# A change to a kernel

A Trainium2 kernel in raw Bass. Each change is traced through the code before it is run; then its result is given, and at the end why.

## The inputs

From the reference program:

~~~python
D_MODEL = 1024
BATCH = 1
SEQ = 256
DEPTH = 2
N_EVEN = (DEPTH + 1) // 2
N_ODD = DEPTH // 2
N_SUB = 3
RMS_EPS = 1e-6
FFN_RES = 0.5
D_FF = ((8 * D_MODEL // 3 + 127) // 128) * 128
POOL_WINDOWS = (2, 4, 8, 16)
POOL_GROUPS = len(POOL_WINDOWS)
POOL_DIM = D_MODEL // 2
POOL_GROUP_DIM = POOL_DIM // POOL_GROUPS
D_SSM = D_MODEL
SSD_HEADDIM = 64
SSD_HEADS = D_SSM // SSD_HEADDIM
SSD_GROUPS = 2
D_STATE = 128
CONV_K = 4
CONV_DIM = D_SSM + 2 * SSD_GROUPS * D_STATE
SSD_CHUNK = 128
IN_AB = POOL_DIM + D_SSM + CONV_DIM + SSD_HEADS
OUT_AB = POOL_DIM + D_SSM
MLA_HEADS = 16
QK_NOPE = 64
QK_ROPE = 32
V_DIM = 64
Q_LORA = 768
KV_LORA = 256
IN_MLA = Q_LORA + KV_LORA + QK_ROPE
ROPE_THETA = 10000.0
Q_BLOCK = 128
DEPTH_2 = 1
MEM_LEN = 256
HEAD_DIM = 64
N_HEADS = D_MODEL // HEAD_DIM
N_KV_GROUPS = 4
HEADS_PER_GROUP = N_HEADS // N_KV_GROUPS
CMP_BLOCK = 32
CMP_STRIDE = 16
SEL_BLOCK = 64
SEL_TOP_N = 16
WINDOW = 512
SEL_Q_CHUNK = 16
CONV_CH = D_MODEL
CONV_WIDTH = 31
def setup_inputs(seed=0):
    out = dict(first_inputs(seed))
    for name, value in second_inputs(seed + 1).items():
        if name != "x":
            out[name + "_2"] = value
    return out
def setup_inputs(seed=0):
    import zlib
    import numpy as np
    out = dict(_drawn_inputs(seed))
    spreads = {}
    factors = {'pool_scale': 6.117,
     'ssd_conv_b': 7.591,
     'ssd_d': 8.0,
     'ssd_norm_g': 4.305,
     'mla_q_norm_g': 8.0,
     'mla_kv_norm_g': 8.0,
     'norm_mix_g_2': 6.385,
     'conv_dw_b_2': 11.392,
     'conv_ln_g_2': 23.351,
     'conv_ln_b_2': 21.917,
     'cmp_pos_2': 3.568,
     'norm_x_g_2': 168.146,
     'norm_ffn_g_2': 11.502,
     'final_norm_g_2': 22.836}
    for name, (base, spread) in spreads.items():
        noise = np.random.default_rng([zlib.crc32(name.encode()), seed]).standard_normal(out[name].shape)
        drawn = base * np.exp(spread * noise) if base else spread * noise
        out[name] = __import__('jax').numpy.asarray(drawn.astype(out[name].dtype))
    for name, factor in factors.items():
        out[name] = (out[name] * factor).astype(out[name].dtype)
    return out
~~~

## The kernel

This version passes the check below. Parts that the changes do not touch are left out, as marked.

~~~python
from contextlib import ExitStack
import math
import numpy as np
import concourse.bass as bass
from concourse import mybir
F32 = mybir.dt.float32
F32R = mybir.dt.float32r
I32 = mybir.dt.int32
ALU = mybir.AluOpType
ACT = mybir.ActivationFunctionType
AX = mybir.AxisListType.X
P = 128
D = 1024
L = 256
QT = L // P
KT = D // P
FF = 2816
FT = FF // P
FG = FT // 2
EPS = 1e-6
NEG = -1e30
BLK = 1024
RING = 6
MODC = 512
N_MOD = 2 * 9 * D // MODC
HEADS = 16
# ... lines 27 to 41 left out
SML, NSML = offsets(SMALL)
# ... lines 43 to 45 left out
def build(nc, a):
    n_stream = N_BLOCKS
    ctx = ExitStack()
    with ctx:
        def sb(name, shape, dt=F32):
            return ctx.enter_context(nc.sbuf_tensor(name, shape, dt))
        def sem(name):
            return ctx.enter_context(nc.semaphore(name))
# ... lines 54 to 56 left out
            def up(self, by=1):
                self.n += by
                return by
# ... lines 60 to 67 left out
        g_hi = sb("g_hi", [P, 2, L], F32R)
        g_lo = sb("g_lo", [P, 2, L], F32R)
        cols = sb("cols", [P, NCOL])
        small = sb("small", [P, NSML])
        cst = sb("cst", [P, NCST])
        modc = sb("modc", [P, 144])
        sg = sb("sg", [P, 8])
        grow = sb("grow", [P, D])
        cb = sb("cb", [P, KT, 32])
        biasc = sb("biasc", [P, QT, 16, HEADS])
# ... lines 78 to 84 stand in the diff
        def col(name, i=0, n=1):
            return cols[:, COL[name][0] + i:COL[name][0] + i + n]
        def cs(name, lo=0, hi=None, rows=P):
            s, e = CST[name]
            return cst[0:rows, s + lo:(e if hi is None else s + hi)]
        def sm(name, lo=0, hi=None, rows=slice(0, P)):
            s, e = SML[name]
            return small[rows, s + lo:(e if hi is None else s + hi)]
        def ar(at, *shape, parts=slice(0, P)):
            n = int(np.prod(shape))
            assert at + n <= AW, (at, shape)
            v = arena[parts, at:at + n]
# ... lines 97 to 99 left out
                return v.rearrange("p (a b c) -> p a b c", b=shape[1], c=shape[2])
            return v
        ident = cs("ident")
# ... lines 103 to 109 stand in the diff
        diag_made, row_summed, row_kept = sem("gate_diagonal_made"), sem("gate_row_summed"), sem("gate_row_kept")
# ... lines 111 to 116 stand in the diff
        def split_hi(act, h):
            s = h % RING
            act.wait_ge(landed[s], 16 * (h // RING + 1))
            if h >= RING:
                act.wait_ge(used, h - (RING - 1))
            E.activation(w_hi[:, s, :], raw[:, s, :], ACT.Copy).then_inc(hi_done, 1)
        def split_lo(dve, h):
            s = h % RING
# ... lines 125 to 128 left out
        def next_split():
# ... lines 130 to 134 left out
            def _(act):
                split_hi(act, h)
            @block.vector
            def _(dve):
                split_lo(dve, h)
            for work in meanwhile:
                work()
        owed = [0]
        def pay_splits():
            while owed[0]:
                owed[0] -= 1
                next_split()
# ... lines 147 to 152 stand in the diff
                    sp.wait_ge(lo_done, i * RING + (s - RING + 1))
                    sp.dma_start(raw[:, s, :], a["stream"][bass.ds(i * RING + s, 1), :, :]
                                 .rearrange("a p n -> p (a n)")).then_inc(landed[s], 16)
            for h in range(n_stream // RING * RING, n_stream):
                sp.wait_ge(lo_done, h - RING + 1)
                sp.dma_start(raw[:, h % RING, :], a["stream"][h, :, :]).then_inc(landed[h % RING], 16)
        oh = ar(0, 512, parts=slice(0, 33))
        ohd = ar(512, 512, parts=slice(0, 32))
        relx = ar(1024, 16, parts=slice(0, 33))
        @block.gpsimd
        def _(pool):
# ... lines 164 to 191 stand in the diff
            dve.wait_ge(mod_used, c * 2 + 2)
            if not first:
                dve.wait_ge(mod_cols, c)
            VE.tensor_copy(modp, ps[6][:, :]).then_inc(mod_kept, 1)
        def mod_turn(pe, c, first=False):
            pe.wait_ge(mod_kept, c + 1)
            if not first:
                pe.wait_ge(mod_added, c)
            for j in range(4):
                last = TE.matmul(ps[7][:, j:j + 1], modp[:, j * P:(j + 1) * P], cs("sel"), start=True, stop=True)
            last.then_inc(mod_cols, 1)
        def mod_add(dve, c):
            dve.wait_ge(mod_cols, c + 1)
            sl = slice(c * 4, c * 4 + 4) if isinstance(c, int) else bass.ds(c * 4, 4)
            bl = slice(COL["mod_b"][0] + c * 4, COL["mod_b"][0] + c * 4 + 4) if isinstance(c, int) \
                else bass.ds(c * 4 + COL["mod_b"][0], 4)
# ... lines 208 to 215 stand in the diff
        def _(dve):
            dve.wait_ge(A.sem, A.n)
            VE.tensor_copy(cb[:, :, :], st[:, 0:8].unsqueeze(2).to_broadcast([P, KT, 32])).then_inc(V.sem, V.up())
        def bias_tables():
            @block.tensor
            def _(pe):
                pe.wait_ge(V.sem, V.n)
                pe.wait_ge(G.sem, G.n)
                pe.wait_ge(inputs.sem, inputs.n)
                TE.matmul(ps[0][0:16, :], relx, oh, start=True, stop=True).then_inc(T.sem, T.up())
                for q in range(QT):
# ... lines 227 to 263 stand in the diff
                    dve.wait_ge(first_in.sem, first_in.n)
                mod_keep(dve, c, first=c == 0)
            @block.tensor
            def _(pe):
                mod_turn(pe, c, first=c == 0)
# ... lines 269 to 307 stand in the diff
                @block.scalar
                def _(act):
                    act.wait_ge(V.sem, V.n)
                    act.wait_ge(A.sem, A.n)
                    for q in range(QT):
                        for s, (b, e) in enumerate(segs):
                            E.activation(dst(q)[:, b:e], src(q)[:, b:e], ACT.Square,
                                           accum_out=st[:, q * n + s:q * n + s + 1]).then_inc(A.sem, A.up())
                @block.vector
                def _(dve):
                    dve.wait_ge(A.sem, A.n)
                    for q in range(QT):
                        for s, (b, e) in enumerate(segs):
                            i = q * n + s
                            VE.tensor_scalar(st[:, 8 + i:9 + i], st[:, i:i + 1], 1.0 / (e - b), EPS,
                                               ALU.mult, ALU.add).then_inc(V.sem, V.up())
                @block.gpsimd
                def _(pool):
                    pool.wait_ge(V.sem, V.n)
                    GE.tensor_tensor(st[:, 16:16 + 2 * n], st[:, 8:8 + 2 * n],
                                       st[:, 60:61].to_broadcast([P, 2 * n]), ALU.pow).then_inc(G.sem, G.up())
                @block.vector
                def _(dve):
                    dve.wait_ge(G.sem, G.n)
                    for q in range(QT):
                        for s, (b, e) in enumerate(segs):
                            i = q * n + s
                            VE.tensor_scalar(dst(q)[:, b:e], src(q)[:, b:e], st[:, 16 + i:17 + i], None, ALU.mult).then_inc(V.sem, V.up())
                        for f in range(2):
                            src_ready[q, f] = V.n
                src = dst
            def pair_slot(kt):
                return (tmp if kt < 4 else act_s)[:, (kt // 2) % 2, :]
            entry = (V.n, A.n)
# ... lines 342 to 345 left out
            def transpose_tile(kt):
                @block.tensor
# ... lines 348 to 353 stand in the diff
                    if kt >= 4 and prior % 2 == 1:
                        pe.wait_ge(A.sem, emptied[prior])
                    for q in range(QT):
                        pe.wait_ge(V.sem, src_ready[q, kt // 4])
                        last = TE.transpose(bank_of(kt)[:, q * P:(q + 1) * P], src(q)[:, kt * P:(kt + 1) * P], ident)
                    last.then_inc(T.sem, T.up())
                turned_at[kt] = T.n
            def empty_tile(kt):
                bank, slot = bank_of(kt)[:, 0:L], pair_slot(kt)[:, (kt % 2) * L:(kt % 2 + 1) * L]
                if kt % 2 == 0:
                    @block.vector
# ... lines 365 to 370 stand in the diff
                            VE.tensor_scalar(slot, bank, scale(kt), None, ALU.mult).then_inc(V.sem, V.up())
                        else:
                            VE.tensor_scalar(slot, bank, scale(kt), shift(kt), ALU.mult, ALU.add).then_inc(V.sem, V.up())
                    emptied[kt] = V.n
                else:
                    @block.scalar
                    def _(act):
                        act.wait_ge(T.sem, turned_at[kt])
                        act.wait_ge(V.sem, entry[0])
                        if scale is None:
                            E.activation(slot, bank, ACT.Copy).then_inc(A.sem, A.up())
                        elif shift is None:
                            E.activation(slot, bank, ACT.Copy, scale=scale(kt)).then_inc(A.sem, A.up())
                        else:
                            E.activation(slot, bank, ACT.Identity, scale=scale(kt), bias=shift(kt)).then_inc(A.sem, A.up())
# ... lines 386 to 390 left out
                def _(act):
                    act.wait_ge(V.sem, emptied[kt])
                    act.wait_ge(A.sem, emptied[kt + 1])
                    E.activation(hi2, src2, ACT.Copy).then_inc(A.sem, A.up())
# ... lines 395 to 400 left out
                def _(dve):
                    dve.wait_ge(A.sem, hi_step[kt])
                    VE.tensor_tensor(lo2, src2, hi2.bitcast(F32), ALU.subtract).then_inc(V.sem, V.up())
# ... lines 404 to 417 left out
            def _(act):
                act.wait_ge(V.sem, V.n)
                act.wait_ge(T.sem, T.n)
                act.wait_ge(used, blocks["pe"])
                E.activation(t_hi[:, kt:kt + n, :].rearrange("p a b -> p (a b)"), src, ACT.Copy).then_inc(A.sem, A.up())
            @block.vector
            def _(dve):
                dve.wait_ge(A.sem, A.n)
                VE.tensor_tensor(t_lo[:, kt:kt + n, :].rearrange("p a b -> p (a b)"), src,
                                   t_hi[:, kt:kt + n, :].rearrange("p a b -> p (a b)").bitcast(F32), ALU.subtract).then_inc(V.sem, V.up())
# ... lines 428 to 459 left out
        def rows_product(n_kt, width, kt0=0, kind=None, put_off=False, chained=False):
# ... lines 461 to 507 left out
                    def _(pe):
                        gate_products(pe)
                    @block.scalar
                    def _(act):
                        gate_keep(act, kind)
# ... lines 513 to 536 left out
            def _(act):
                act.wait_ge(T.sem, T.n)
                act.wait_ge(used, blocks["pe"])
                act.wait_ge(V.sem, V.n)
                E.activation(tmp[0:n, 0, 0:L], bank[0:n, 0:L], ACT.Copy).then_inc(A.sem, A.up())
# ... lines 542 to 556 left out
            def _(pe):
                pe.wait_ge(A.sem, A.n)
                for q in range(QT):
                    last = TE.transpose(bank[:, q * n:(q + 1) * n], tmp[0:n, 0, q * P:(q + 1) * P], ident[0:n, 0:n])
                last.then_inc(T.sem, T.up())
# ... lines 562 to 593 left out
        def mod_first(c):
# ... lines 595 to 601 left out
        def ffn(call, n_mod, mod0, residual):
# ... lines 603 to 609 left out
            def pe_body(pe, i, first, last_body, mod):
# ... lines 611 to 631 left out
                if last_body:
                    for q in range(QT):
                        qs = slice(q * P, (q + 1) * P)
                        for t in range(2):
# ... lines 636 to 639 left out
                            for f in range(2):
                                fs = slice(f * 512, (f + 1) * 512)
# ... lines 642 to 651 left out
                for t in range(2):
# ... lines 653 to 655 left out
                    for q in range(QT):
                        qs = slice(q * P, (q + 1) * P)
                        for f in range(2):
                            fs = slice(f * 512, (f + 1) * 512)
# ... lines 660 to 687 left out
            def act_body(act, i, static, mod, more):
# ... lines 689 to 722 left out
            def emit(lo, hi, mod_of):
                loop = hi - lo > 1
                @block.tensor
                def _(pe):
# ... lines 727 to 729 left out
                    if loop:
                        with pe.Fori(lo, hi) as i:
                            pe_body(pe, i, False, False, mod_of(i))
                    else:
                        pe_body(pe, lo, lo == 0, lo == FG - 1, mod_of(lo))
                @block.scalar
                def _(act):
                    if loop:
                        with act.Fori(lo, hi) as i:
# ... lines 739 to 745 stand in the diff
                        with dve.Fori(lo, hi) as i:
                            dve_body(dve, i, False, mod_of(i))
                    else:
                        dve_body(dve, lo, True, mod_of(lo))
# ... lines 750 to 753 left out
            if n_mod:
# ... lines 755 to 779 left out
        def add_residual(kind):
            for q in range(QT):
                @block.vector
                def _(dve):
# ... lines 784 to 795 left out
                    for f in range(2):
                        fs = slice(f * 512, (f + 1) * 512)
                        if kind is not None:
                            dve.wait_ge(V.sem, V.n - 1)
                            VE.tensor_tensor(x[:, q, fs], x[:, q, fs], product[:, f, :], ALU.add).then_inc(V.sem, V.up())
# ... lines 801 to 808 stand in the diff
                def _(dve):
                    dve.wait_ge(T.sem, T.n)
                    dve.wait_ge(used, blocks["pe"])
                    dve.wait_ge(A.sem, A.n)
                    dve.wait_ge(mod_added, (max(sh, sc) + 8) // 4)
# ... lines 814 to 828 stand in the diff
        zt = ar(7268, QT, D)
        xdt, xde = ar(0, QT, D), ar(2048, D)
# ... lines 831 to 835 left out
        flat = {id(v): ar(s0 + 32 * k, 32) for k, v in enumerate((dtr, dtm, dte, dtu, dtv, adt, acs, eacs))}
# ... lines 837 to 841 left out
        def _(pool):
            pool.wait_ge(T.sem, T.n)
            pool.wait_ge(used, blocks["pe"])
            GE.memset(xb[:, :, 0:3], 0.0).then_inc(G.sem, G.up())
            GE.memset(up[:, :, 0:16], 0.0).then_inc(G.sem, G.up())
        def step_sizes():
            narrow_turn(16, ps[7])
            @block.vector
            def _(dve):
                dve.wait_ge(T.sem, T.n)
                dve.wait_ge(used, blocks["pe"])
                for q in range(QT):
                    VE.tensor_tensor(dtr[:, q, :], ps[7][:, q * 16:(q + 1) * 16], rowv[:, 0:16], ALU.add).then_inc(V.sem, V.up())
# ... lines 855 to 860 left out
            def _(act):
                act.wait_ge(V.sem, V.n)
                E.activation(dte, dtu, ACT.Exp).then_inc(A.sem, A.up())
                E.activation(alog, rowv[:, 16:32], ACT.Exp).then_inc(A.sem, A.up())
            @block.vector
            def _(dve):
                dve.wait_ge(A.sem, A.n)
                VE.tensor_scalar(dtu, dte, 1.0, None, ALU.add).then_inc(V.sem, V.up())
            @block.scalar
            def _(act):
                act.wait_ge(V.sem, V.n)
                E.activation(dtv, dtu, ACT.Ln).then_inc(A.sem, A.up())
# ... lines 873 to 887 left out
        def evac_xbc(pair, bank):
            dst = xb[:, 2 * pair:2 * pair + 2, 3:259] if pair < 6 else up[:, 2 * pair - 12:2 * pair - 10, 16:272]
            @block.scalar
            def _(act):
                act.wait_ge(T.sem, T.n)
                act.wait_ge(used, blocks["pe"])
                act.wait_ge(V.sem, V.n)
                E.activation(dst, bank[:, :].rearrange("p (a b) -> p a b", b=L), ACT.Copy).then_inc(A.sem, A.up())
# ... lines 896 to 898 left out
            def _(dve):
                dve.wait_ge(A.sem, A.n)
                dve.wait_ge(G.sem, G.n)
                for k in range(4):
                    for tl in (2 * pair, 2 * pair + 1):
# ... lines 904 to 906 left out
                        else:
                            VE.scalar_tensor_tensor(out=xc[:, tl, :], in0=xb[:, tl, k:k + L],
                                                      scalar=col("conv_w", 12 * k + tl), in1=xc[:, tl, :],
                                                      op0=ALU.mult, op1=ALU.add).then_inc(V.sem, V.up())
# ... lines 911 to 913 left out
            def _(act):
                act.wait_ge(V.sem, V.n)
                E.activation(xc[:, 2 * pair:2 * pair + 2, :], xc[:, 2 * pair:2 * pair + 2, :], ACT.Silu).then_inc(A.sem, A.up())
# ... lines 917 to 923 left out
        def window_step():
# ... lines 925 to 927 left out
            def _(dve):
                if step == 0:
                    dve.wait_ge(A.sem, A.n)
                    dve.wait_ge(G.sem, G.n)
                if step < 7:
                    dve.wait_ge(V.sem, V.n)
                for g, win in enumerate(windows):
# ... lines 935 to 937 left out
                    if step < 4 and w_ < win:
                        cur = up[:, g, :] if step == 0 else win_buf[g][1 - step % 2]
                        VE.tensor_tensor(win_buf[g][step % 2][:, 2 * w_:272], cur[:, 2 * w_:272],
                                           cur[:, w_:272 - w_], ALU.add).then_inc(V.sem, V.up())
                    elif step == 4:
                        VE.tensor_scalar(out[:, 16:272], total[:, 16:272], 1.0 / win, None, ALU.mult).then_inc(V.sem, V.up())
                    elif step == 5:
# ... lines 945 to 950 stand in the diff
        while win_at[0] < 7:
            window_step()
# ... lines 953 to 957 left out
        def _(pe):
            pe.wait_ge(V.sem, V.n)
            for c in range(QT):
# ... lines 961 to 966 stand in the diff
        @block.vector
        def _(dve):
# ... lines 969 to 974 left out
            for g in range(4):
                VE.tensor_scalar(tmp[:, g // 2, (g % 2) * L:(g % 2 + 1) * L],
                                   ps[4 + g // 2][:, (g % 2) * L:(g % 2 + 1) * L], col("pool_scale", g), None, ALU.mult).then_inc(V.sem, V.up())
# ... lines 978 to 996 left out
                def _(act):
                    act.wait_ge(V.sem, V.n)
                    E.activation(dend, dend, ACT.Exp).then_inc(A.sem, A.up())
                    E.activation(eacs, acs, ACT.Exp).then_inc(A.sem, A.up())
            if n % 2 == 0 and n < 4:
                @block.vector
                def _(dve):
                    dve.wait_ge(T.sem, T.n)
                    dve.wait_ge(used, blocks["pe"])
                    VE.tensor_copy(xs[:, q, t0 * P:(t0 + 4) * P], bank[:, :]).then_inc(V.sem, V.up())
# ... lines 1007 to 1070 left out
            def _(act):
                act.wait_ge(V.sem, less_at[n])
                E.activation(decay[:, n % 2, :], decay[:, n % 2, :], ACT.Exp).then_inc(A.sem, A.up())
# ... lines 1074 to 1076 left out
        for n in range(-1, 8):
# ... lines 1078 to 1083 left out
                def _(pe):
                    for g_ in range(2):
                        last = TE.matmul(ps[4 + g_][:, :], xc[:, 10 + g_, P:2 * P], state[:, g_ * 512:(g_ + 1) * 512],
                                         start=True, stop=True)
                    last.then_inc(T.sem, T.up())
# ... lines 1089 to 1108 left out
            def _(dve):
# ... lines 1110 to 1121 left out
                if n in (4, 5):
                    dve.wait_ge(V.sem, gone_at[n])
                    VE.tensor_tensor(ys[:, 1, gs], ys[:, 1, gs], act_s[:, n % 2, :], ALU.add).then_inc(V.sem, V.up())
                    dve.wait_ge(T.sem, y_at[3])
                    VE.tensor_tensor(ys[:, 0, gs], ys[:, 0, gs], ps[n % 2][:, :], ALU.add).then_inc(V.sem, V.up())
# ... lines 1127 to 1131 left out
        def _(dve):
            dve.wait_ge(V.sem, V.n)
            for g in range(2):
                dve.wait_ge(T.sem, y_at[5 + 2 * g])
                VE.tensor_tensor(ys[:, 1, g * 512:(g + 1) * 512], ys[:, 1, g * 512:(g + 1) * 512], ps[2 + g][:, :],
                                   ALU.add).then_inc(V.sem, V.up())
            for g in range(2):
                dve.wait_ge(V.sem, V.n - 1)
                VE.tensor_tensor(ys[:, 1, g * 512:(g + 1) * 512], ys[:, 1, g * 512:(g + 1) * 512],
                                   zt[:, 1, g * 512:(g + 1) * 512], ALU.mult).then_inc(V.sem, V.up())
        turn(lambda q: ys[:, q, :], KT, [(0, 512), (512, 1024)], lambda k: col("ssd_norm", k), None,
# ... lines 1143 to 1154 stand in the diff
                at.append(at[-1] + P * len(kts))
            width = at[-1]
            prep_done, prep_free, exp_done, sc_free, pt_done, pt_evac, out_done = {}, {}, {}, {}, {}, {}, {}
            s_used, pv_done = {}, {}
            start = (V.n, A.n)
            for step in range(n + 3):
                h = step
                if prepare is not None and h < n:
                    prepare(h, prep_done, prep_free, start)
                h = step - 1
                if 0 <= h < n:
# ... lines 1166 to 1180 left out
                    def _(dve):
                        dve.wait_ge(T.sem, prep_free[h])
                        if bias is None:
                            VE.tensor_scalar(sl, bank[:, 0:width], scale, None, ALU.mult).then_inc(V.sem, V.up())
# ... lines 1185 to 1214 left out
                    def _(act):
                        act.wait_ge(T.sem, s_used[h])
                        E.activation(tmp[:, h % 2, 0:width], pbank[:, 0:width], ACT.Copy).then_inc(A.sem, A.up())
                        pt_evac[h] = A.n
# ... lines 1219 to 1253 left out
        def _(dve):
# ... lines 1255 to 1257 left out
            TWO_PI = 2 * math.pi
            parts, rest = [], TWO_PI
# ... lines 1260 to 1284 left out
        def _(act):
            act.wait_ge(V.sem, V.n)
            E.activation(sinr, ang, ACT.Sin).then_inc(A.sem, A.up())
            E.activation(cosr, rnd, ACT.Sin).then_inc(A.sem, A.up())
# ... lines 1289 to 1301 left out
        rows_product(KT, D, put_off=True)
# ... lines 1303 to 1322 left out
        rows_product(6, D, put_off=True)
# ... lines 1324 to 1332 left out
        def _(dve):
            dve.wait_ge(A.sem, A.n)
            for q in range(QT):
                q3 = qm[:, q, :].rearrange("p (h d) -> p h d", d=96)
                rope(dve, None, q3[:, :, 64:96], q, HEADS, q3[:, :, 64:80], q3[:, :, 80:96])
        for part in range(2):
            rows_product(2, D, kt0=6, chained=True, put_off=True)
            def keep_kv(q):
                for f in range(2):
                    src = ps[2 * q + f][:, :].rearrange("p (h d) -> p h d", d=P)
# ... lines 1343 to 1378 left out
        rows_product(KT, D, kind=(mod_at(1, 5), 1.0), put_off=True)
# ... lines 1380 to 1382 left out
        def norm_rows(gain):
            @block.gpsimd
            def _(pool):
                pool.wait_ge(V.sem, V.n)
                pool.dma_start(grow[:, :], a[gain][0:1, :].to_broadcast([P, D])).then_inc(later.sem, later.up(16))
            for q in range(QT):
                @block.scalar
                def _(act):
# ... lines 1391 to 1393 left out
                    for f in range(2):
                        fs = slice(f * 512, (f + 1) * 512)
                        act.wait_ge(V.sem, x_ready[q, f])
                        E.activation(ar(XN, QT, D)[:, q, fs], x[:, q, fs], ACT.Square, scale=1.0 / 32,
                                       accum_out=st[:, 2 * q + f:2 * q + f + 1]).then_inc(A.sem, A.up())
# ... lines 1399 to 1406 left out
                def _(dve):
                    dve.wait_ge(G.sem, G.n)
                    dve.wait_ge(later.sem, later.n)
                    for f in range(2):
                        fs = slice(f * 512, (f + 1) * 512)
# ... lines 1412 to 1450 left out
            def _(act):
                act.wait_ge(T.sem, T.n)
                act.wait_ge(used, blocks["pe"])
                act.wait_ge(V.sem, cin_step.get(pair - 2, cin_at))
                E.activation(s, bank[:, L:2 * L], ACT.Sigmoid).then_inc(A.sem, A.up())
            @block.vector
            def _(dve):
                dve.wait_ge(A.sem, A.n)
                VE.tensor_tensor(cin[:, pair, 30:286], bank[:, 0:L], s, ALU.mult).then_inc(V.sem, V.up())
# ... lines 1460 to 1463 left out
                def _(act):
                    act.wait_ge(T.sem, T.n)
                    act.wait_ge(used, blocks["pe"])
                    E.activation(gates[:, :, :].rearrange("p a b -> p (a b)"), ps[7][:, 0:96], ACT.Sigmoid).then_inc(A.sem, A.up())
# ... lines 1468 to 1486 left out
        def _(pool):
            pool.wait_ge(V.sem, V.n)
            pool.wait_ge(A.sem, A.n)
            GE.memset(act_s[:, :, :], 0.0).then_inc(G.sem, G.up())
        def evac_cmp_in(pair, bank):
            b3 = bank[:, :].rearrange("p (a b) -> p a b", b=L)
            dst = cmp_in[pair]
            @block.scalar
            def _(act):
                act.wait_ge(T.sem, T.n)
                act.wait_ge(used, blocks["pe"])
                for half in range(2):
                    src = b3[64 * half:64 * half + 64]
# ... lines 1500 to 1516 left out
                def _(act):
                    act.wait_ge(T.sem, T.n)
                    act.wait_ge(used, blocks["pe"])
                    E.activation(dst[:, 2 * pair:2 * pair + 2, :].rearrange("p a b -> p (a b)"), bank[:, :],
                                   ACT.Copy).then_inc(A.sem, A.up())
# ... lines 1522 to 1526 left out
        for kind in range(2):
            src = cmp_in[kind]
# ... lines 1529 to 1573 left out
        for which in range(2):
# ... lines 1575 to 1589 left out
        for _i in range(5):
# ... lines 1591 to 1596 left out
        rows_product(KT, D, chained=True, put_off=True)
# ... lines 1598 to 1621 left out
        def _(act):
            act.wait_ge(V.sem, V.n)
            E.activation(square, cv, ACT.Square).then_inc(A.sem, A.up())
# ... lines 1625 to 1650 left out
        def _(act):
            act.wait_ge(V.sem, V.n)
            E.activation(pn, pn, ACT.Exp).then_inc(A.sem, A.up())
# ... lines 1654 to 1669 left out
            def _(dve):
                dve.wait_ge(T.sem, T.n)
                dve.wait_ge(used, blocks["pe"])
                VE.tensor_scalar(rstd, ps[7][:, 0:L], 1.0 / D, EPS, ALU.mult, ALU.add).then_inc(V.sem, V.up())
            @block.scalar
            def _(act):
                act.wait_ge(V.sem, V.n)
                E.activation(rstd, rstd, ACT.Sqrt).then_inc(A.sem, A.up())
            @block.vector
            def _(dve):
                dve.wait_ge(A.sem, A.n)
                VE.reciprocal(rstd, rstd).then_inc(V.sem, V.up())
                dve.wait_ge(V.sem, V.n)
                VE.tensor_tensor(cv, cv, rstd.unsqueeze(1).to_broadcast([P, KT, L]), ALU.mult).then_inc(V.sem, V.up())
            @block.scalar
            def _(act):
                act.wait_ge(V.sem, V.n)
                for k in range(KT):
                    E.activation(cv[:, k, :], cv[:, k, :], ACT.Silu, scale=col("ln_g", k), bias=col("ln_b", k)).then_inc(A.sem, A.up())
# ... lines 1689 to 1697 left out
            def _(act):
                act.wait_ge(T.sem, T.n)
                act.wait_ge(used, blocks["pe"])
                act.wait_ge(V.sem, V.n)
                E.activation(tmp[:, 1, :], ps[6][:, :], ACT.Copy).then_inc(A.sem, A.up())
# ... lines 1703 to 1725 left out
        rows_product(KT, D, chained=True)
# ... lines 1727 to 1742 left out
        def _(dve):
# ... lines 1744 to 1746 left out
            for q in range(QT):
                for f in range(2):
                    fs = slice(f * 512, (f + 1) * 512)
# ... lines 1750 to 1766 left out
        def _(dve):
            dve.wait_ge(biasld.sem, biasld.n)
# ... lines 1769 to 1788 left out
        rows_product(KT, D, put_off=True)
        kx, vx, qx, ox = ar(2048, KT, L), ar(4096, QT, D), ar(6144, KT, L), ar(8192, QT, D)
        @block.tensor
        def _(pe):
            pe.wait_ge(later.sem, later.n)
# ... lines 1794 to 1797 left out
        rows_product(KT, D, put_off=True)
# ... lines 1799 to 1811 left out
        rows_product(KT, D, put_off=True)
# ... lines 1813 to 1817 left out
        def _(sp):
            sp.wait_ge(V.sem, V.n)
            sp.dma_start(a["out"].rearrange("(q p) d -> p q d", p=P), x[:, :, :]).then_inc(stored.sem, stored.up(16))
            sp.wait_ge(stored.sem, stored.n)
# ... lines 1822 to 1841 left out
def pack_stream(i):
    ab, mi, w = i["ab_w_in"][0], i["mla_w_in"][0], i["w_in_2"][0]
    uq, ukv, xkv = i["mla_w_uq"][0], i["mla_w_ukv"][0], i["xkv_w_2"][0]
    parts = [
# ... lines 1846 to 1879 left out
def pack_small(i):
# ... lines 1881 to 1884 left out
    relb = np.concatenate([i["rel_bias_2"], np.zeros((96, 16), f)], axis=0)
# ... lines 1886 to 1937 left out
~~~

## The check

Each version is built for the chip and then run in the instruction-level simulator with its race detector on. The run must end, and the outputs must be finite and agree with the reference within bounds. A version can fail by a data race, a semaphore race, a deadlock, NaN or inf, wrong values, a read of memory that it has not written, or a refusal by the build. The simulator fills memory that was never written with NaN and refuses most reads of bytes that still belong to an earlier tile.

## Change 1, to the kernel above

~~~diff
--- before.py
+++ after.py
@@ -78,7 +78,8 @@
         st = sb("st", [P, 64])
         rowv = sb("rowv", [P, 48])
         posi = sb("posi", [P, QT], I32)
-        AW = 16448
+        u_keep = sb("u_keep", [16, 384])
+        AW = 16464
         arena = sb("arena", [P, AW])
         ps = [ctx.enter_context(nc.psum_tensor(f"ps{i}", [P, 512], F32)) for i in range(8)]
         u_dram = nc.dram_tensor("u_scratch", [HEADS, P, 384], F32, kind="Internal").ap()
@@ -103,7 +104,7 @@
         V, A, T, G = Count("vector_steps"), Count("scalar_steps"), Count("tensor_steps"), Count("pool_steps")
         landed = [sem(f"block_landed{i}") for i in range(RING)]
         hi_done, lo_done, used = sem("block_hi_done"), sem("block_lo_done"), sem("block_used")
-        mod_landed = [sem("mod_landed0"), sem("mod_landed1")]
+        mod_landed = [[sem(f"mod_landed{pair}{half}") for half in range(2)] for pair in range(3)]
         mod_used = sem("mod_half_used")
         gated, gate_hi, gate_lo = sem("hidden_gated"), sem("hidden_hi_done"), sem("hidden_lo_done")
         silu_done = sem("silu_done")
@@ -111,6 +112,7 @@
         mod_kept, mod_cols, mod_added = sem("mod_kept"), sem("mod_columns"), sem("mod_added")
         inputs, later, scratch, stored = Count("inputs_landed"), Count("rows_landed"), Count("scratch_stored"), Count("output_stored")
         biasld, first_in = Count("bias_landed"), Count("columns_and_constants_landed")
+        small_in = Count("small_weights_landed")
         block = ctx.enter_context(nc.Block())
         E, VE, TE, GE = nc.scalar, nc.vector, nc.tensor, nc.gpsimd
         blocks = {"pe": 0, "hi": 0, "lo": 0}
@@ -147,6 +149,8 @@
         @block.sync
         def _(sp):
             for s in range(RING):
+                if s == 2:
+                    sp.wait_ge(mod_landed[0][1], 32)
                 sp.dma_start(raw[:, s, :], a["stream"][s, :, :]).then_inc(landed[s], 16)
             with sp.Fori(1, n_stream // RING) as i:
                 for s in range(RING):
@@ -164,28 +168,41 @@
             for dst, src in ((cols[:, :], a["cols"]), (cst[:, :], a["const"])):
                 pool.dma_start(dst, src).then_inc(first_in.sem, first_in.up(16))
             for dst, src in ((x[:, :, :], a["x"].rearrange("(q p) d -> p q d", p=P)),
-                             (small[:, :], a["small"]), (rowv[:, :], a["rows"][0:1, :].to_broadcast([P, 48])),
+                             (rowv[:, :], a["rows"][0:1, :].to_broadcast([P, 48])),
                              (posi[:, :], a["positions"]), (oh, a["onehot"][:, 0:512]), (ohd, a["onehot"][0:32, 512:1024]),
                              (relx[0:32, :], a["small"][0:32, SML["relb"][0]:SML["relb"][1]])):
                 pool.dma_start(dst, src).then_inc(inputs.sem, inputs.up(16))
+            pool.dma_start(small[:, :], a["small"]).then_inc(small_in.sem, small_in.up(16))
             GE.memset(relx[32:33, :], NEG).then_inc(G.sem, G.up())
             pool.wait_ge(G.sem, G.n)
             GE.memset(st[:, 60:62], -0.5).then_inc(G.sem, G.up())
-        mraw = ar(2048, 2, 4, MODC)
-        modp = ar(6144, MODC)
-        def mod_load(act, half, c, first=False):
-            if not first:
+        PRE = 4
+        modp = ar(1616, MODC)
+        mraw = [[ar(2128 + (2 * pair + half) * 4 * MODC, 4, MODC) for half in range(2)] for pair in range(3)]
+        def mod_pair(c):
+            return c % 3 if isinstance(c, int) and c < PRE else 1
+        def mod_load(act, half, c, extra=0):
+            if isinstance(c, int) and c < 3:
+                pass
+            elif isinstance(c, int) and c <= PRE:
+                act.wait_ge(mod_used, max((c - 3) * 2 + half + 1, extra))
+            else:
                 act.wait_ge(mod_used, c * 2 + (half - 1))
-            act.dma_start(mraw[:, half, :, :], (a["mod_w"][c, half, :, :] if isinstance(c, int) else
+            pair = mod_pair(c)
+            act.dma_start(mraw[pair][half], (a["mod_w"][c, half, :, :] if isinstance(c, int) else
                           a["mod_w"][bass.ds(c, 1), half, :, :].rearrange("a p n -> p (a n)"))
-                          .rearrange("p (t n) -> p t n", t=4)).then_inc(mod_landed[half], 16)
+                          .rearrange("p (t n) -> p t n", t=4)).then_inc(mod_landed[pair][half], 16)
+        def mod_landings(c):
+            if isinstance(c, int) and c < PRE:
+                return 16 * (c // 3 + 1)
+            return c * 16 - 16 * (PRE - 2)
         def mod_products(pe, c, first=False):
             for half in range(2):
-                pe.wait_ge(mod_landed[half], c * 16 + 16)
+                pe.wait_ge(mod_landed[mod_pair(c)][half], mod_landings(c))
                 if half == 0 and not first:
                     pe.wait_ge(mod_kept, c)
                 for t in range(4):
-                    last = TE.matmul(ps[6][32 * t:32 * t + 32, :], cb[:, half * 4 + t, :], mraw[:, half, t, :],
+                    last = TE.matmul(ps[6][32 * t:32 * t + 32, :], cb[:, half * 4 + t, :], mraw[mod_pair(c)][half][:, t, :],
                                      start=(half == 0), stop=(half == 1), tile_position=(0, 32 * t))
                 last.then_inc(mod_used, 1)
         def mod_keep(dve, c, first=False):
@@ -208,8 +225,9 @@
             VE.tensor_tensor(modc[:, sl], ps[7][:, 0:4], cols[:, bl], ALU.add).then_inc(mod_added, 1)
         @block.scalar
         def _(act):
-            for half in range(2):
-                mod_load(act, half, 0, first=True)
+            for c in range(3):
+                for half in range(2):
+                    mod_load(act, half, c)
             act.wait_ge(first_in.sem, first_in.n)
             E.activation(st[:, 0:8], col("c", 0, 8), ACT.Silu).then_inc(A.sem, A.up())
         @block.vector
@@ -227,37 +245,55 @@
                     for n in range(N_CMP):
                         d0 = 256 + q * P - (16 * n + 31)
                         last = TE.matmul(ps[1][:, (q * 16 + n) * 16:(q * 16 + n + 1) * 16], ohd[:, d0:d0 + P],
-                                         sm("relb", rows=slice(0, 32)), start=True, stop=True)
+                                         relx[0:32, :], start=True, stop=True)
                 last.then_inc(T.sem, T.up())
             @block.vector
             def _(dve):
                 dve.wait_ge(T.sem, T.n)
                 dve.wait_ge(used, blocks["pe"])
-                VE.tensor_copy(ar(1100, 512, parts=slice(0, 16)), ps[0][0:16, :]).then_inc(V.sem, V.up())
+                VE.tensor_copy(u_keep[:, :], ps[0][0:16, 0:384]).then_inc(V.sem, V.up())
                 for q in range(QT):
                     VE.tensor_copy(biasc[:, q, 0:N_CMP, :],
                                      ps[1][:, q * 256:q * 256 + N_CMP * 16].rearrange("p (n h) -> p n h", h=16)).then_inc(V.sem, V.up())
-            @block.scalar
-            def _(act):
-                act.wait_ge(V.sem, V.n)
-                act.dma_start(u_dram, ar(1100, 384, parts=slice(0, 16)).unsqueeze(1)
-                                      .to_broadcast([HEADS, P, 384])).then_inc(scratch.sem, scratch.up(16))
-        PRE = 5
+        def normalize(src, dst, src_ready, landed_first=None):
+            pooled = {}
+            halves = (slice(0, 512), slice(512, 1024))
+            for q in range(QT):
+                @block.scalar
+                def _(act):
+                    act.wait_ge(A.sem, A.n)
+                    act.wait_ge(T.sem, T.n)
+                    act.wait_ge(used, blocks["pe"])
+                    if landed_first is not None:
+                        act.wait_ge(landed_first.sem, landed_first.n)
+                    for f, fs in enumerate(halves):
+                        act.wait_ge(V.sem, src_ready[q, f])
+                        E.activation(dst(q)[:, fs], src(q)[:, fs], ACT.Square, scale=1.0 / 32,
+                                       accum_out=st[:, 2 * q + f:2 * q + f + 1]).then_inc(A.sem, A.up())
+                @block.gpsimd
+                def _(pool):
+                    pool.wait_ge(A.sem, A.n)
+                    GE.tensor_scalar(st[:, 8 + q:9 + q], st[:, 2 * q:2 * q + 1], st[:, 2 * q + 1:2 * q + 2], EPS,
+                                       ALU.add, ALU.add).then_inc(G.sem, G.up())
+                    pool.wait_ge(G.sem, G.n)
+                    GE.tensor_tensor(st[:, 16 + q:17 + q], st[:, 8 + q:9 + q], st[:, 60:61], ALU.pow).then_inc(G.sem, G.up())
+                pooled[q] = G.n
+            @block.vector
+            def _(dve):
+                for q in range(QT):
+                    dve.wait_ge(G.sem, pooled[q])
+                    for f, fs in enumerate(halves):
+                        VE.tensor_scalar(dst(q)[:, fs], src(q)[:, fs], st[:, 16 + q:17 + q], None, ALU.mult).then_inc(V.sem, V.up())
+                        src_ready[q, f] = V.n
+        XN = AW - 2048
+        first_norm = {(q, f): V.n for q in range(QT) for f in range(2)}
         for c in range(PRE):
-            if c == 2:
-                for _i in range(RING):
-                    next_split()
-                bias_tables()
             @block.tensor
             def _(pe):
                 if c == 0:
                     pe.wait_ge(V.sem, V.n)
                     pe.wait_ge(first_in.sem, first_in.n)
                 mod_products(pe, c, first=c == 0)
-            @block.scalar
-            def _(act):
-                for half in range(2):
-                    mod_load(act, half, c + 1)
             @block.vector
             def _(dve):
                 if c == 0:
@@ -269,39 +305,28 @@
             @block.vector
             def _(dve):
                 mod_add(dve, c)
+            if c == 0:
+                @block.scalar
+                def _(act):
+                    for half in range(2):
+                        mod_load(act, half, 3)
+                bias_tables()
+            if c == 1:
+                normalize(lambda q: x[:, q, :], lambda q: ar(XN, QT, D)[:, q, :], first_norm, landed_first=inputs)
+                for _i in range(2):
+                    next_split()
+        @block.scalar
+        def _(act):
+            for half in range(2):
+                mod_load(act, half, PRE, extra=2 * PRE)
         x_ready = {}
         kt_ready = {}
         turned = {"at": (0, 0)}
-        def turn(src, n_kt, segs=None, scale=None, shift=None, kt0=0, dst=None, ready=None):
-            halves = (slice(0, 512), slice(512, 1024))
+        def turn(src, n_kt, segs=None, scale=None, shift=None, kt0=0, dst=None, ready=None, done=False, mods_before=0):
             src_ready = ready or {(q, f): V.n for q in range(QT) for f in range(2)}
-            pooled = {}
             if segs and segs[0] == (0, D):
-                for q in range(QT):
-                    @block.scalar
-                    def _(act):
-                        act.wait_ge(A.sem, A.n)
-                        act.wait_ge(T.sem, T.n)
-                        act.wait_ge(used, blocks["pe"])
-                        for f, fs in enumerate(halves):
-                            act.wait_ge(V.sem, src_ready[q, f])
-                            E.activation(dst(q)[:, fs], src(q)[:, fs], ACT.Square, scale=1.0 / 32,
-                                           accum_out=st[:, 2 * q + f:2 * q + f + 1]).then_inc(A.sem, A.up())
-                    @block.gpsimd
-                    def _(pool):
-                        pool.wait_ge(A.sem, A.n)
-                        GE.tensor_scalar(st[:, 8 + q:9 + q], st[:, 2 * q:2 * q + 1], st[:, 2 * q + 1:2 * q + 2], EPS,
-                                           ALU.add, ALU.add).then_inc(G.sem, G.up())
-                        pool.wait_ge(G.sem, G.n)
-                        GE.tensor_tensor(st[:, 16 + q:17 + q], st[:, 8 + q:9 + q], st[:, 60:61], ALU.pow).then_inc(G.sem, G.up())
-                    pooled[q] = G.n
-                @block.vector
-                def _(dve):
-                    for q in range(QT):
-                        dve.wait_ge(G.sem, pooled[q])
-                        for f, fs in enumerate(halves):
-                            VE.tensor_scalar(dst(q)[:, fs], src(q)[:, fs], st[:, 16 + q:17 + q], None, ALU.mult).then_inc(V.sem, V.up())
-                            src_ready[q, f] = V.n
+                if not done:
+                    normalize(src, dst, src_ready)
                 src = dst
             elif segs:
                 n = len(segs)
@@ -348,6 +373,10 @@
                 def _(pe):
                     if kt == 0:
                         pe.wait_ge(A.sem, entry[1])
+                    if mods_before and kt == 2:
+                        pe.wait_ge(mod_kept, mods_before)
+                    if mods_before and kt == 3:
+                        pe.wait_ge(mod_added, mods_before)
                     prior = kt - 2
                     if kt >= 4 and prior % 2 == 0:
                         pe.wait_ge(V.sem, emptied[prior])
@@ -365,6 +394,8 @@
                     def _(dve):
                         dve.wait_ge(T.sem, turned_at[kt])
                         dve.wait_ge(A.sem, entry[1])
+                        if done and kt == 0:
+                            dve.wait_ge(V.sem, entry[0])
                         if scale is None:
                             VE.tensor_copy(slot, bank).then_inc(V.sem, V.up())
                         elif shift is None:
@@ -739,7 +770,7 @@
                             act_body(act, i, False, mod_of(i), True)
                     else:
                         m = mod_of(lo)
-                        act_body(act, lo, True, m, m is not None and lo + 1 < n_mod)
+                        act_body(act, lo, True, m, m is not None and lo + 1 < n_mod + (call == 0))
                 @block.vector
                 def _(dve):
                     if loop:
@@ -801,8 +832,7 @@
                         else:
                             VE.tensor_tensor(x[:, q, fs], x[:, q, fs], ps[2 * q + f][:, :], ALU.add).then_inc(V.sem, V.up())
                         x_ready[q, f] = V.n
-        XN = AW - 2048
-        def norm_x(gain, mods=None):
+        def norm_x(gain, mods=None, ready=None, mods_before=0):
             if mods is not None:
                 sh, sc = mods
                 @block.vector
@@ -814,15 +844,29 @@
                     VE.scalar_tensor_tensor(out=sg[:, :], in0=modc[:, sc:sc + 8], scalar=1.0, in1=gain(0, 8),
                                               op0=ALU.add, op1=ALU.mult).then_inc(V.sem, V.up())
                 turn(lambda q: x[:, q, :], KT, [(0, D)], lambda k: sg[:, k:k + 1], lambda k: modc[:, sh + k:sh + k + 1],
-                     dst=lambda q: ar(XN, QT, D)[:, q, :], ready=dict(x_ready) or None)
+                     dst=lambda q: ar(XN, QT, D)[:, q, :], ready=ready or dict(x_ready), done=ready is not None,
+                     mods_before=mods_before)
             else:
                 turn(lambda q: x[:, q, :], KT, [(0, D)], lambda k: gain(k, 1), None,
-                     dst=lambda q: ar(XN, QT, D)[:, q, :], ready=dict(x_ready) or None)
+                     dst=lambda q: ar(XN, QT, D)[:, q, :], ready=dict(x_ready))
         def mod_at(layer, which):
             return layer * 72 + which * 8
-        norm_x(lambda k, n: col("norm_g", k, n), (mod_at(0, 0), mod_at(0, 1)))
+        owed[0] = RING - 2
+        norm_x(lambda k, n: col("norm_g", k, n), (mod_at(0, 0), mod_at(0, 1)), ready=first_norm, mods_before=PRE)
         ffn(0, FG, PRE, (mod_at(0, 2), 0.5))
-        norm_x(lambda k, n: col("norm_g", 8 + k, n), (mod_at(0, 3), mod_at(0, 4)))
+        @block.tensor
+        def _(pe):
+            mod_products(pe, PRE + FG)
+        @block.vector
+        def _(dve):
+            mod_keep(dve, PRE + FG)
+        @block.tensor
+        def _(pe):
+            mod_turn(pe, PRE + FG)
+        @block.vector
+        def _(dve):
+            mod_add(dve, PRE + FG)
+        norm_x(lambda k, n: col("norm_g", 8 + k, n), (mod_at(0, 3), mod_at(0, 4)), mods_before=PRE + FG + 1)
         xb = ar(0, 12, 259)
         xc = ar(3108, 12, L)
         up = ar(6180, 4, 272)
@@ -945,6 +989,10 @@
                         VE.tensor_tensor(out[:, 16:32], total[:, 16:32], cs("recip", 16 * g, 16 * g + 16), ALU.mult).then_inc(V.sem, V.up())
                     elif step == 6:
                         VE.tensor_tensor(out[:, 16:272], out[:, 16:272], up[:, g, 16:272], ALU.subtract).then_inc(V.sem, V.up())
+        @block.scalar
+        def _(act):
+            act.dma_start(u_dram, u_keep[:, :].unsqueeze(1)
+                          .to_broadcast([HEADS, P, 384])).then_inc(scratch.sem, scratch.up(16))
         meanwhile.append(window_step)
         rows_product(KT, D, chained=True, put_off=True)
         meanwhile.clear()
@@ -961,6 +1009,8 @@
                 TE.matmul(ps[7][:, c * 16:(c + 1) * 16], cs("upper"), adt[:, c, :], start=True, stop=True)
             TE.matmul(ps[7][:, 32:48], cs("ones"), adt[:, 0, :], start=True, stop=True).then_inc(T.sem, T.up())
             for g in range(4):
+                if g == 0:
+                    pe.wait_ge(small_in.sem, small_in.n)
                 TE.matmul(ps[4 + g // 2][:, (g % 2) * L:(g % 2 + 1) * L], sm("pool_w", g * P, (g + 1) * P),
                             win_buf[g][WIN_LAST[g]][:, 16:272], start=True, stop=True).then_inc(T.sem, T.up())
         pooled_at = T.n
@@ -1143,12 +1193,12 @@
              dst=lambda q: xs[:, q, :])
         rows_product(12, D, kind=(mod_at(0, 5), 1.0), put_off=True)
         add_residual((mod_at(0, 5), 1.0))
-        mod_first(PRE + FG)
+        mod_first(PRE + FG + 1)
         norm_x(lambda k, n: col("norm_g", 16 + k, n), (mod_at(0, 6), mod_at(0, 7)))
-        ffn(1, FG, PRE + FG, (mod_at(0, 8), 0.5))
-        mod_first(PRE + 2 * FG)
+        ffn(1, FG, PRE + FG + 1, (mod_at(0, 8), 0.5))
+        mod_first(PRE + 2 * FG + 1)
         norm_x(lambda k, n: col("norm_g", 24 + k, n), (mod_at(1, 0), mod_at(1, 1)))
-        ffn(2, N_MOD - PRE - 2 * FG, PRE + 2 * FG, (mod_at(1, 2), 0.5))
+        ffn(2, N_MOD - PRE - 2 * FG - 1, PRE + 2 * FG + 1, (mod_at(1, 2), 0.5))
         def attention(n, spans, dk, scores, values, dv, out, scale, bias, prepare=None, v0=0):
             at = [0]
             for kts in spans:
~~~

### Trace

1. Hunks in order.
 - u_keep [16,384] is new, and AW goes from 16448 to 16464.
 - mod_landed becomes 3 pairs by 2 halves; small_in is new.
 - The sync queue waits on `mod_landed[0][1]` at 32 before stream block 2.
 - small leaves `inputs`. PRE goes from 5 to 4; modp and mraw move in the arena; mod_load, mod_landings and mod_products are re-indexed.
 - Three loads are issued up front. bias_tables reads relx and writes u_keep.
 - normalize is split out of turn and run at c == 1. Two splits come early and four are owed.
 - turn gains done and mods_before. ffn call 0 loads one extra mod block, and mod 15 runs between ffn 0 and the second norm.
 - The u_dram store moves to the mixing part; pool_w waits on small_in; later mod starts are written with `+ 1`, which makes up for the lower PRE.

2. Arena layout. oh is 0..512, ohd 512..1024, relx 1024..1040, modp 1616..2128. mraw starts at 2128 and holds six pieces of 2048, so it ends at 2128 + 12288 = 14416. XN = 16464 - 2048 = 14416. The pieces meet exactly, so normalize's output from 14416 to 16464 touches no mraw byte. Growth is 1536 + 64 bytes per partition; several widths are left out, so no total can be formed.

3. Do reloads overwrite a live mraw piece?
 - c = 0, 1, 2 go to pairs 0, 1, 2 with no wait, all fresh.
 - c = 3 goes to pair 0 after mod_used >= 1 (half 0) or 2 (half 1); c = 0 gives exactly those.
 - c = 4: `extra=2 * PRE` makes the wait max(3 + half, 8) = 8, after all products of c = 0..3. It uses pair 1, last read by c = 1.
 - c = 5 waits 9 or 10, given by c = 4's halves. c = 15 waits 29 or 30, given by c = 14's halves.
 Every reload follows its reader.

4. Landing counts. Pair 0: c = 0 needs 16 and c = 3 needs 16 * (3 // 3 + 1) = 32. Pairs 1 and 2 need 16 for c = 1 and 2. On pair 1 c = 4 needs 64 - 32 = 32, the second landing; c = 15 needs 240 - 32 = 208 = 13 landings (c = 1, 4..15); c = 16 needs 224 = 14. Could two DMAs be in flight on one semaphore, which the Trainium skill's DMA engine page warns about? A second load waits for mod_used, which follows products that waited for the first landing in full. The counts are unambiguous.

5. Does the new sync wait close a cycle? Block 2 needs c = 3 half 1, whose load needs mod_used >= 2, hence products of c = 0, hence cb, hence Silu. Scalar order is six loads, Silu, loads of c = 3, squares, two hi splits, load of c = 4. Silu needs only first_in. The two splits use blocks 0 and 1, issued before the wait. DVE's split_lo needs those hi steps, then keeps c = 2; PE reaches products of c = 3 with its load already issued; scalar then passes mod_used >= 8. No cycle.

6. bias_tables at c == 0. PE waits V, G and inputs; relx[0:32] comes from an inputs DMA and row 32 from the pool memset counted in G. The view has 32 rows by 16 columns, the same slice of a["small"] as relb. The oh product fills ps[0][0:16]; DVE copies 384 columns to u_keep, a legal PSUM read. ps[0] and ps[1] are reused by PE only after it waits src_ready, a V value beyond these copies.

7. normalize at c == 1. The squares write st[:, 0:4], where Silu put its result; is cb's read over? first_norm holds V.n after the cb copy, and `act.wait_ge(V.sem, src_ready[q, f])` waits for it. x is covered by landed_first=inputs. Pool adds and powers, waiting on its own G between; DVE waits pooled[q], so the second write of dst follows the square. first_norm is then updated in place.

8. First turn with done. PE can transpose kt = 0 before sg exists. Does the evacuation read sg too early? DVE now waits entry[0] at kt == 0, scalar waits entry[0] at each odd kt, and entry[0] includes sg's increment. sg waits `mod_added` for (8 + 8) // 4 = 4 blocks, exactly PRE. PE holds kt == 2 for mod_kept and kt == 3 for mod_added, which fits ps[6] and ps[7] being those banks; bank_of is left out.

9. Owed splits: owed[0] = 4 brings blocks 2..5. Where pay_splits is called is left out; put_off products followed by ffn use the same counter.

10. Mod numbering. ffn 0 runs 4..14; at lo = 10, 11 < 11 + 1 allows the load of 15. The block after it runs products with mod_kept >= 15, keep with mod_used >= 32, turn with mod_kept >= 16 and mod_added >= 15, and add with mod_cols >= 16. ffn 1 runs 16..26, ffn 2 has 36 - 4 - 22 - 1 = 9, so 27..35. All 36 are covered once. The second norm needs (32 + 8) // 4 = 10, already done.

11. Does mod 15 collide with its surroundings? PE writes ps[6] after its own last ffn products. If the gate row were held in ps[6] or ps[7], a scalar read could still be pending; gate_products' banks are left out, so nothing printed shows a conflict. The next turn has mods_before = 16 for kt 2 and 3.

12. Mixing buffers over modp (inside xb) and mraw pair 1 (over up, zt and part of xs). The pool memsets wait T.n, which counts transposes queued on PE after products and turn of 15; by the Trainium skill's tensor engine page matmuls complete in program order. mod_first(16) later loads over zt; its own waits are left out, but scalar, which issues it, has already waited V past zt's last reader in the following turn.

13. u_keep store. Scalar issues it after V waits in two turns, all beyond the bias copies, and nothing rewrites u_keep. The reload's position is left out. small: the printed pool_w reader follows small_in on PE; other readers of small are unseen.

14. Weighing. No printed line gives a fault. The riskiest new access is the early transposing and emptying, where sg could be read before it is written; `if done and kt == 0: dve.wait_ge(V.sem, entry[0])` closes it. What remains is the unseen gate banks beside the mod 15 products, which would be a data race. The forecast is a pass.

Verdict before the run: it passes the check (chance of passing: 75 in 100).

### Result

The version passed the check. It also gave the right result on a Trainium2 chip.

## Why change 1 passed

A near version failed with a data race:

~~~text
RaceCondition: Single-core race (core 0)
READ(sg) without proper synchronization with prior op WRITE(sg) which is DVE instruction #19, but this READ is only synchronized with DVE instructions through #18.
Prior Instruction I-389 : DVE TensorScalarPtr wait:S[mod_added]>=4 out=[dt.float32@sg_set:[[8, 128], [1, 8]]] in=[dt.float32@modc_set+8:[[144, 128], [1, 8]], 1, dt.float32@cols_set+152:[[576, 128], [1, 8]]] op0=AluOpType.add reverse0=False op1=AluOpType.mult reverse1=False apply_transpose=False is_tensor_scalar_addr=False is_scalar_tensor_tensor=True is_tensor_tensor_scan=False negate_second_output=False  update:S[vector_steps]++1
[cut]
~~~

From that version to this one (the hunks that bear on the fault; 7 others are left out):

~~~diff
--- before.py
+++ after.py
@@ -395,4 +395,6 @@
                         dve.wait_ge(T.sem, turned_at[kt])
                         dve.wait_ge(A.sem, entry[1])
+                        if done and kt == 0:
+                            dve.wait_ge(V.sem, entry[0])
                         if scale is None:
                             VE.tensor_copy(slot, bank).then_inc(V.sem, V.up())
~~~

The change's weakest place is the first `turn` with `done`. Normalizing now runs at `c == 1`, before `sg` is written, and PE's transpose of `kt == 0` waits on V only for `src_ready` values from then. So DVE's `dve.wait_ge(T.sem, turned_at[kt])` no longer implies that `sg` is finished.

In the kernel before the change `turn` wrote the normalized rows after `sg` on DVE and stored those later V counts in `src_ready`; PE waited on them, so the T wait covered `sg`.

`if done and kt == 0: dve.wait_ge(V.sem, entry[0])` restores this, since `entry` is taken after `sg` increments V. Later even `kt` follow it on DVE; odd ones have `act.wait_ge(V.sem, entry[0])`.

The near version lacks that line. Its message names the unsynchronized write: `sg` is DVE instruction #19, and the read is ordered only through #18. Counting one DVE instruction per split, #18 is the `mod_add` of c = 3, whose `mod_added` >= 4 the `sg` write itself waits on. The reader is cut; it is likely DVE's `kt == 0` evacuation, which takes `sg[:, k:k + 1]` as scale.

The deciding rule is the message's, and the Trainium skill's Vector engine page agrees: the DRAIN does not make a same-engine read-after-write safe.

The trace in hindsight. The forecast was right, and for the right cause. Step 8 decided it: it asked whether the evacuation reads `sg` before it is written and found the `entry[0]` waits; step 14 named that line. The recounts hold: mraw ends at 14416 = XN, 13 landings on pair 1 by c = 15, 36 mod blocks in all.

Step 8's match of the waits to `ps[6]` and `ps[7]`, step 9, step 11's gate banks and step 12's account of where block 16 is loaded rested on left-out lines. The clean run shows no race in the simulator at step 11's place, the only other fault that step 14 left open; the right chip result is a separate, single observation.

To carry over. When normalization is moved ahead of the write of a per-column scale, check that the evacuation reading that scale still waits for its writer, even on the same engine, because the transpose's wait no longer covers it.
